# Third Strassen–Winograd pair in the down projection, with on-chip buffers rebalanced and the branch merge raised in priority

A Trainium2 kernel in Tile, reviewed for correctness before it was run.

## The reference

~~~python
import jax, jax.numpy as jnp
from jax import lax
import numpy as np
D_MODEL = 2048
BATCH = 1
SEQ = 256
DEPTH = 1
MEM_LEN = 256
CONV_DIM = D_MODEL // 2
CONV_KERNEL = 31
SCONV_DIM = D_MODEL // 2
SCONV_KERNEL = 3
XATTN_DIM = D_MODEL // 2
XATTN_HEADS = 4
XATTN_HEAD_DIM = XATTN_DIM // XATTN_HEADS
N_BRANCH = 3
D_FF = 4 * D_MODEL
EPS = 1e-6
IN_SIZES = (CONV_DIM, CONV_DIM, SCONV_DIM, SCONV_DIM, SCONV_DIM, XATTN_DIM, N_BRANCH * D_MODEL)
IN_DIM = int(sum(IN_SIZES))
IN_SPLITS = tuple(int(v) for v in np.cumsum(IN_SIZES)[:-1])
kernel_name = "hybrid_conformer_shortconv_memxattn_block"
def rms_norm(x, g):
    xf = x.astype(jnp.float32)
    y = xf * lax.rsqrt(jnp.mean(xf * xf, axis=-1, keepdims=True) + EPS)
    return (y * g.astype(jnp.float32)).astype(x.dtype)
def layer_norm(x, g, b):
    xf = x.astype(jnp.float32)
    mu = jnp.mean(xf, axis=-1, keepdims=True)
    var = jnp.mean(jnp.square(xf - mu), axis=-1, keepdims=True)
    y = (xf - mu) * lax.rsqrt(var + EPS)
    return (y * g.astype(jnp.float32) + b.astype(jnp.float32)).astype(x.dtype)
def causal_depthwise_conv(u, w):
    k, c = w.shape
    return lax.conv_general_dilated(
        u, w[:, None, :].astype(u.dtype),
        window_strides=(1,), padding=[(k - 1, 0)],
        dimension_numbers=("NWC", "WIO", "NWC"),
        feature_group_count=c)
def memory_cross_attention(q, mem_n, w_kv):
    b, s, _ = q.shape
    m = mem_n.shape[1]
    kv = mem_n @ w_kv
    k, v = jnp.split(kv, 2, axis=-1)
    qh = q.reshape(b, s, XATTN_HEADS, XATTN_HEAD_DIM)
    kh = k.reshape(b, m, XATTN_HEADS, XATTN_HEAD_DIM)
    vh = v.reshape(b, m, XATTN_HEADS, XATTN_HEAD_DIM)
    scale = XATTN_HEAD_DIM ** -0.5
    scores = jnp.einsum("bshd,bmhd->bhsm", qh, kh).astype(jnp.float32) * scale
    probs = jax.nn.softmax(scores, axis=-1).astype(v.dtype)
    o = jnp.einsum("bhsm,bmhd->bshd", probs, vh)
    return o.reshape(b, s, XATTN_DIM)
def hybrid_layer(x, mem, g_mix_pre, w_in, conv_a_w, conv_a_b, ln_a_g, ln_a_b, w_a_out,
                 conv_b_w, w_b_out, g_mem, w_kv, w_x_out, w_o, g_mix_post,
                 g_mlp_pre, w_up, w_down, g_mlp_post):
    b, s, d = x.shape
    h = rms_norm(x, g_mix_pre)
    proj = h @ w_in
    a_val, a_gate, sb, sc, sx, q, gates = jnp.split(proj, IN_SPLITS, axis=-1)
    a = a_val * jax.nn.sigmoid(a_gate)
    a = causal_depthwise_conv(a, conv_a_w) + conv_a_b
    a = jax.nn.silu(layer_norm(a, ln_a_g, ln_a_b))
    y_a = a @ w_a_out
    u = causal_depthwise_conv(sc * sx, conv_b_w)
    y_b = (sb * u) @ w_b_out
    mem_n = rms_norm(mem, g_mem)
    y_x = memory_cross_attention(q, mem_n, w_kv) @ w_x_out
    g = jax.nn.sigmoid(gates).reshape(b, s, N_BRANCH, d)
    merged = g[:, :, 0] * y_a + g[:, :, 1] * y_b + g[:, :, 2] * y_x
    x = x + rms_norm(merged @ w_o, g_mix_post)
    h = rms_norm(x, g_mlp_pre)
    f = jnp.square(jax.nn.relu(h @ w_up)) @ w_down
    x = x + rms_norm(f, g_mlp_post)
    return x
def setup_inputs(seed: int = 0) -> dict:
    key = jax.random.key(seed)
    ks = jax.random.split(key, 24)
    f32 = jnp.float32
    def nrm(k, shape, scale):
        return jax.random.normal(k, shape, f32) * scale
    def gain(k, shape):
        return 1.0 + 0.02 * jax.random.normal(k, shape, f32)
    L, D = DEPTH, D_MODEL
    return {
        "x": nrm(ks[0], (BATCH, SEQ, D), 1.0),
        "mem": nrm(ks[1], (BATCH, MEM_LEN, D), 1.0),
        "g_mix_pre": gain(ks[2], (L, D)),
        "w_in": nrm(ks[3], (L, D, IN_DIM), D ** -0.5),
        "conv_a_w": nrm(ks[4], (L, CONV_KERNEL, CONV_DIM), CONV_KERNEL ** -0.5),
        "conv_a_b": nrm(ks[5], (L, CONV_DIM), 0.02),
        "ln_a_g": gain(ks[6], (L, CONV_DIM)),
        "ln_a_b": nrm(ks[7], (L, CONV_DIM), 0.02),
        "w_a_out": nrm(ks[8], (L, CONV_DIM, D), CONV_DIM ** -0.5),
        "conv_b_w": nrm(ks[9], (L, SCONV_KERNEL, SCONV_DIM), SCONV_KERNEL ** -0.5),
        "w_b_out": nrm(ks[10], (L, SCONV_DIM, D), SCONV_DIM ** -0.5),
        "g_mem": gain(ks[11], (L, D)),
        "w_kv": nrm(ks[12], (L, D, 2 * XATTN_DIM), D ** -0.5),
        "w_x_out": nrm(ks[13], (L, XATTN_DIM, D), XATTN_DIM ** -0.5),
        "w_o": nrm(ks[14], (L, D, D), D ** -0.5),
        "g_mix_post": gain(ks[15], (L, D)),
        "g_mlp_pre": gain(ks[16], (L, D)),
        "w_up": nrm(ks[17], (L, D, D_FF), D ** -0.5),
        "w_down": nrm(ks[18], (L, D_FF, D), D_FF ** -0.5),
        "g_mlp_post": gain(ks[19], (L, D)),
    }
def reference(x, mem, g_mix_pre, w_in, conv_a_w, conv_a_b, ln_a_g, ln_a_b, w_a_out,
              conv_b_w, w_b_out, g_mem, w_kv, w_x_out, w_o, g_mix_post,
              g_mlp_pre, w_up, w_down, g_mlp_post):
    for l in range(DEPTH):
        x = hybrid_layer(x, mem, g_mix_pre[l], w_in[l], conv_a_w[l], conv_a_b[l],
                         ln_a_g[l], ln_a_b[l], w_a_out[l], conv_b_w[l], w_b_out[l],
                         g_mem[l], w_kv[l], w_x_out[l], w_o[l], g_mix_post[l],
                         g_mlp_pre[l], w_up[l], w_down[l], g_mlp_post[l])
    return x
_drawn_inputs = setup_inputs
def setup_inputs(seed=0):
    import zlib
    import numpy as np
    out = dict(_drawn_inputs(seed))
    spreads = {}
    factors = {'conv_a_b': 3.23,
     'ln_a_g': 28.102,
     'ln_a_b': 30.125,
     'g_mem': 8.0,
     'g_mix_post': 3.691,
     'g_mlp_pre': 13.712,
     'g_mlp_post': 18.513}
    for name, (base, spread) in spreads.items():
        noise = np.random.default_rng([zlib.crc32(name.encode()), seed]).standard_normal(out[name].shape)
        drawn = base * np.exp(spread * noise) if base else spread * noise
        out[name] = __import__('jax').numpy.asarray(drawn.astype(out[name].dtype))
    for name, factor in factors.items():
        out[name] = (out[name] * factor).astype(out[name].dtype)
    return out
~~~

## The kernel before

This version passed the check below.

~~~python
from contextlib import ExitStack
import concourse.bass as bass
import concourse.tile as tile
from concourse import mybir
from concourse.masks import make_identity
from concourse._compat import with_exitstack
F32 = mybir.dt.float32
F32R = mybir.dt.float32r
BF16 = mybir.dt.bfloat16
AF = mybir.ActivationFunctionType
ALU = mybir.AluOpType
AX = mybir.AxisListType
P = 128
D = 2048
T = 256
KD = D // P
CH = 1024
NH = 4
HD = 256
FF = 8192
EPS = 1e-6
KA = 31
KB = 3
NC5 = 512
QS = HD ** -0.5
C_AV, C_AG, C_SB, C_SC, C_SX, C_Q, C_G = 0, 1024, 2048, 3072, 4096, 5120, 6144
V_MIX, V_MEM, V_MLP = 0, 16, 32
V_CAB, V_LNG, V_LNB = 48, 56, 64
V_CBW = 72
V_CAW = 96
V_N = 96 + KA * 8
TAPS = 3
X_PAIRS = ((0, 8), (1, 9), (2, 10))
GATES = ((0, 3), (2, 3), (0, 3))
O_PAIRS = ((0, 4), (1, 5), (2, 6))
D_PAIRS = ((0, 4), (1, 5))
TQ = ((0, 0), (1, 0), (0, 1), (1, 1))
LOOK = 4
PRIO = 400
RAW = 6
@with_exitstack
def tile_hybrid_block(ctx, tc, x, head, xT, mem, memT, vecs, w_in, w_a_out, w_b_out, w_kv, w_x_out, w_o,
                      g_mix_post, w_up, w_down, g_mlp_post, out):
    nc = tc.nc
    const = ctx.enter_context(tc.tile_pool(name="const", bufs=1))
    wp = ctx.enter_context(tc.tile_pool(name="wp", bufs=2))
    big = ctx.enter_context(tc.tile_pool(name="big", bufs=13))
    sm = ctx.enter_context(tc.tile_pool(name="sm", bufs=2))
    dram = ctx.enter_context(tc.tile_pool(name="dram", bufs=1, space=bass.MemoryType.DRAM))
    ps = ctx.enter_context(tc.tile_pool(name="ps", bufs=8, space=bass.MemoryType.PSUM))
    uid = [0]
    def name(p):
        uid[0] += 1
        return f"{p}_{uid[0]}"
    def bank():
        return ps.tile([P, 512], F32, tag="bank", name=name("bank"))
    def t8(shape, dt=F32):
        return big.tile(shape, dt, tag="t8", name=name("t8"))
    def t1k(cols=T, bufs=6):
        return sm.tile([P, cols], F32, tag=f"t{cols}", name=name("s"), bufs=bufs)
    def tiny(cols, bufs=12):
        return sm.tile([P, cols], F32, tag=f"tiny{cols}", name=name("y"), bufs=bufs)
    def mm(o, a, b, start, stop):
        nc.tensor.matmul(o, a, b, start=start, stop=stop)
    units = []
    ready = []
    pace = [None]
    def plan(w, row0, col0, nk=KD, sizes=None, gain=None):
        k = 0
        got = []
        for s in sizes or [2] * (nk // 2):
            units.append((w, row0 + k * P, col0, s, None if gain is None else gain + k))
            got.append((len(units) - 1, k, s))
            k += s
        return got
    def plan_rows(w, row0, col0, nk, pairs=(), lead=2, hold=0):
        taken = [k for p in pairs for k in p]
        rows = [("row", k, None) for k in range(nk) if k not in taken]
        parts = [(4 * j + at, what, k, j) for j, (k0, k1) in enumerate(pairs)
                 for what, k, at in (("first", k0, 0), ("second", k1, 1), ("outer", k0, 4.5), ("inner", k0, 6.5))]
        parts = [p[1:] for p in sorted(parts)]
        order, among = rows[:lead], rows[lead:-1]
        for n, p in enumerate(parts):
            while n >= hold and among and (len(among) - 0.5) * (len(parts) - hold) >= (len(rows) - 1 - lead) * (len(parts) - n):
                order.append(among.pop(0))
            order.append(p)
        got = []
        for what, k, j in order + among + rows[-1:]:
            units.append((w, row0 + k * P, col0, (what, j), None))
            got.append((what, k, j, len(units) - 1))
        return got, pairs
    held = {}
    def row_tiles():
        return (wp.tile([P, 2, NC5], F32R, tag="wh", name=name("wh"), bufs=5),
                wp.tile([P, 2, NC5], F32R, tag="wl", name=name("wl"), bufs=5))
    def fetch_row(w, r0, c0, what, j):
        part = slice(0, 2)
        if what == "inner":
            raw = held.pop(("first", j))
            del held["second", j]
        else:
            raw = wp.tile([P, 2, NC5], F32, tag="raw", name=name("raw"), bufs=RAW)
        if what == "outer":
            a, b = held["first", j], held["second", j]
            nc.vector.tensor_tensor(raw[:, 0], a[:, 1], b[:, 0], ALU.add)
            nc.vector.tensor_tensor(raw[:, 1], raw[:, 0], b[:, 1], ALU.add)
        elif what != "inner":
            nc.sync.dma_start(raw, w[r0:r0 + P, c0:c0 + 2 * NC5].rearrange("p (c n) -> p c n", c=2))
            held[what, j] = raw
            if what == "first":
                part = slice(1, 2)
        h, l = row_tiles()
        nc.scalar.copy(h[:, part], raw[:, part])
        pace[0] = nc.vector.tensor_tensor(l[:, part], raw[:, part], h[:, part].bitcast(F32), ALU.subtract).ins
        if what == "first":
            nc.gpsimd.dma_start(raw[:, 1], raw[:, 0], accum_op=ALU.add)
        elif what == "second":
            nc.gpsimd.dma_start(held["first", j][:, 0], raw[:, 0], accum_op=ALU.add)
        ready.append([(h[:, q], l[:, q]) for q in range(2)])
    def fetch_next():
        w, r0, c0, s, gain = units[len(ready)]
        if isinstance(s, tuple):
            return fetch_row(w, r0, c0, *s)
        raw = wp.tile([P, s, NC5], F32, tag="raw", name=name("raw"), bufs=RAW)
        nc.sync.dma_start(raw, w[r0:r0 + s * P, c0:c0 + NC5].rearrange("(k p) n -> p k n", p=P))
        h = wp.tile([P, s, NC5], F32R, tag="wh", name=name("wh"), bufs=5)
        l = wp.tile([P, s, NC5], F32R, tag="wl", name=name("wl"), bufs=5)
        if gain is None:
            nc.scalar.copy(h, raw)
            pace[0] = nc.vector.tensor_tensor(l, raw, h.bitcast(F32), ALU.subtract).ins
        else:
            for j in range(s):
                g = vec[:, gain + j:gain + j + 1]
                nc.scalar.mul(h[:, j, :], raw[:, j, :], g)
                pace[0] = nc.vector.scalar_tensor_tensor(l[:, j, :], raw[:, j, :], g, h[:, j, :].bitcast(F32),
                                                         ALU.mult, ALU.subtract).ins
        parts = [(h[:, j, :], l[:, j, :]) for j in range(s)]
        ready.append(parts)
    def fetch(upto):
        with tc.high_priority(offset=PRIO):
            while len(ready) <= min(upto, len(units) - 1):
                fetch_next()
    taps = []
    steps = []
    def between(ntaps=TAPS):
        if steps:
            steps.pop(0)()
        with tc.issue_after(pace[0]):
            for _ in range(min(ntaps, len(taps))):
                taps.pop(0)()
    def soon():
        return tc.high_priority(offset=2 * PRIO)
    def drain():
        while steps:
            steps.pop(0)()
    def in_unit(u):
        fetch(u + LOOK)
        return ready[u]
    def mm_channels(acc, k0, nk, parts, act, low_first, ts=None):
        lo = 0 if ts is None else ts.start
        both = [b.rearrange("p (h t) -> p h t", h=2) for b in acc]
        both = both if ts is None else [b[:, :, ts] for b in both]
        acts = [act(k0 + j) if ts is None else act(k0 + j)[:, :, ts] for j in range(len(parts))]
        def high():
            for j, (wh, wl) in enumerate(parts):
                for c in range(4):
                    mm(both[c], wh[:, c * P:(c + 1) * P], acts[j], k0 + j == 0 and lo == 0, k0 + j == nk - 1)
        def low():
            for j, (wh, wl) in enumerate(parts):
                for c in range(4):
                    mm(both[c][:, 0], wl[:, c * P:(c + 1) * P], acts[j][:, 0], False, False)
        for part in (low, high) if low_first else (high, low):
            part()
    def channels_first(group, act, nk=KD, late=None):
        acc = [bank() for _ in range(4)]
        turn = {u: (len(group) - n) % 2 == 1 for n, (u, k0, s) in enumerate(group)}
        turn[group[0][0]] = False
        lists = [group]
        if late is not None:
            lag = len(late) // 2
            lists = [group[lag:]]
            for t in range(2):
                for u, k0, s in group[:lag]:
                    w = in_unit(u)
                    mm_channels(acc, k0, nk, w, act, turn[u], slice(t * P, (t + 1) * P))
                    late.pop(0)()
        for u, k0, s in lists[0]:
            w = in_unit(u)
            mm_channels(acc, k0, nk, w, act, turn[u])
            if (k0 + s) % 4 == 0:
                between()
        return acc
    def mm_tokens(b, t, k, nk, wh, wl, a, cs=slice(0, NC5)):
        ts = slice(t * P, (t + 1) * P)
        b = b[:, :cs.stop - cs.start]
        mm(b, a[:, 0, ts], wh[:, cs], k == 0, False)
        mm(b, a[:, 0, ts], wl[:, cs], False, False)
        mm(b, a[:, 1, ts], wh[:, cs], False, k == nk - 1)
    def tokens_first(group, act, nk=KD, late=None, fine=False):
        acc = [bank() for _ in range(3 if fine else 2)]
        parts = [[(acc[0], slice(0, NC5))], [(acc[1], slice(0, NC5))]]
        if fine:
            parts[1] = [(acc[1], slice(0, T)), (acc[2], slice(T, NC5))]
        def do(group, t, parts):
            for u, k0, s in group:
                w = in_unit(u)
                for j in range(s):
                    for b, cs in parts:
                        mm_tokens(b, t, k0 + j, nk, *w[j], act(k0 + j), cs)
        for unit in group if late is None else group[:-4]:
            u, k0, s = unit
            w = in_unit(u)
            for j in range(s):
                for t in range(2):
                    for b, cs in parts[t]:
                        mm_tokens(b, t, k0 + j, nk, *w[j], act(k0 + j), cs)
            if (k0 + s) % 4 == 0:
                between()
        if late is not None:
            for t in range(2):
                do(group[-4:-2], t, parts[t])
                late.pop(0)(acc)
                for part in parts[t]:
                    do(group[-2:], t, [part])
                    late.pop(0)(acc)
        return acc
    def block(rows, act, forms=None, gathered=None):
        todo = []
        rows, pairs = rows
        def tile_of(k, t):
            return lambda: [act(k)[:, i, t * P:(t + 1) * P] for i in range(2)]
        def form(j, i):
            return lambda: [f[:, j, i, :] for f in forms]
        for what, k, j, u in rows:
            if what == "row":
                todo += [(u, f"C{t + 1}{2 - q}", tile_of(k, t), q) for t, q in TQ]
            elif what == "first":
                todo.append((u, "P1", tile_of(k, 0), 1))
            elif what == "second":
                todo += [(u, "C11", tile_of(k, 0), 1), (u, "C12", form(j, 3), 0)]
            elif what == "outer":
                todo += [(u, "P6", form(j, 1), 0), (u, "C21", tile_of(pairs[j][1], 1), 1)]
            else:
                todo += [(u, "Q5", form(j, 0), 1), (u, "P7", form(j, 2), 0)]
        todo[:8] = sorted(todo[:8], key=lambda x: x[1])
        last = {x[1]: i for i, x in enumerate(todo)}
        end = max((i for c, i in last.items() if c[0] != "C"), default=None)
        acc = {}
        for i, (u, c, a, q) in enumerate(todo):
            wh, wl = in_unit(u)[q]
            ah, al = a()
            first = c not in acc
            if first:
                acc[c] = bank()
            mm(acc[c], ah, wh, first, False)
            mm(acc[c], ah, wl, False, False)
            mm(acc[c], al, wh, False, i == last[c])
            if i == end:
                with soon():
                    gathered(acc)
            if i % 8 == 7:
                between()
        return acc
    def t512():
        return sm.tile([P, NC5], F32, tag="u512", name=name("u"), bufs=3)
    def gather(acc, sums):
        p1, u2 = sums(0, 1), t512()
        nc.scalar.copy(p1, acc["P1"])
        nc.vector.tensor_tensor(u2, acc["P6"], p1, ALU.add)
        nc.vector.tensor_tensor(sums(1, 1), acc["P7"], u2, ALU.add)
        nc.vector.tensor_tensor(sums(0, 0), acc["Q5"], u2, ALU.subtract)
        nc.vector.tensor_tensor(sums(1, 0), acc["Q5"], sums(1, 1), ALU.subtract)
    def gather_add(acc, sums):
        p1, u3 = t512(), t512()
        nc.scalar.copy(p1, acc["P1"])
        nc.vector.tensor_tensor(sums(0, 1), acc["P1"], sums(0, 1), ALU.add)
        nc.vector.tensor_tensor(p1, acc["P6"], p1, ALU.add)
        nc.vector.tensor_tensor(u3, acc["P7"], p1, ALU.add)
        nc.vector.tensor_tensor(p1, acc["Q5"], p1, ALU.subtract)
        nc.vector.tensor_tensor(sums(1, 1), sums(1, 1), u3, ALU.add)
        nc.vector.tensor_tensor(u3, acc["Q5"], u3, ALU.subtract)
        nc.vector.tensor_tensor(sums(0, 0), sums(0, 0), p1, ALU.add)
        nc.vector.tensor_tensor(sums(1, 0), sums(1, 0), u3, ALU.add)
    def halves(b, dst):
        t = t1k()
        nc.scalar.copy(t, b[:, T:])
        nc.vector.tensor_tensor(dst, b[:, :T], t, ALU.add)
    def split(src, dst_h, dst_l):
        nc.scalar.copy(dst_h, src)
        nc.vector.tensor_tensor(dst_l, src, dst_h.bitcast(F32), ALU.subtract)
    def pair(tiles):
        return lambda k: tiles[k // 4][:, k % 4]
    g_gate, g_y, g_up, g_dn = {}, {}, {}, {}
    g_q = [plan(w_in, 0, C_Q + i * NC5, sizes=[1, 1] + [2] * 7 if i == 0 else None) for i in range(2)]
    g_k, g_v, g_ag, g_av = [None] * 2, [None] * 2, [None] * 2, [None] * 2
    def plan_conformer(i):
        g_ag[i] = plan(w_in, 0, C_AG + i * NC5)
        g_av[i] = plan(w_in, 0, C_AV + i * NC5)
    plan_conformer(0)
    plan_conformer(1)
    for i in range(2):
        g_k[i] = plan(w_kv, 0, i * NC5)
        g_v[i] = plan(w_kv, 0, CH + i * NC5)
    def lagged(b, w):
        for n in range(2):
            g_gate[b, n] = plan_rows(w_in, 0, C_G + b * D + n * 2 * NC5, KD, X_PAIRS[:GATES[b][n]])
            g_y[b, n] = plan_rows(w, 0, n * 2 * NC5, 8)
    g_sc, g_sx, g_sb = [], [], []
    lagged(2, w_x_out)
    for i in range(2):
        g_sc.append(plan(w_in, 0, C_SC + i * NC5))
        g_sx.append(plan(w_in, 0, C_SX + i * NC5))
        g_sb.append(plan(w_in, 0, C_SB + i * NC5))
    lagged(1, w_b_out)
    lagged(0, w_a_out)
    g_o = [plan_rows(w_o, 0, 0, KD, O_PAIRS, hold=5), None] + [plan(w_o, 0, n * NC5) for n in (2, 3)]
    for blk in range(4):
        for g in range(4):
            g_up[blk, g] = plan(w_up, 0, blk * D + g * NC5, gain=V_MLP)
        for n in range(2):
            if blk < 3 or n == 0:
                g_dn[blk, n] = plan_rows(w_down, blk * D, n * 2 * NC5, KD, D_PAIRS, lead=4)
    for n in (2, 3):
        g_dn[3, n] = plan(w_down, 3 * D, n * NC5)
    vec = const.tile([P, V_N], F32, name="vec")
    ones = const.tile([P, P], F32, name="ones")
    nc.vector.memset(ones, 1.0)
    warm = const.tile([P, 1], F32, name="warm")
    nc.scalar.activation(warm, ones[:, 0:1], AF.Square)
    raws = {}
    def load_T(src, goff, tiles, k0, n):
        if src is head:
            both = t8([P, 1 + T])
            nc.sync.dma_start(both, head)
            raw = both[:, 1:].rearrange("p (k t) -> p k t", k=1)
        else:
            raw = t8([P, n, T])
            nc.sync.dma_start(raw, src[k0 * P:(k0 + n) * P, :].rearrange("(k p) t -> p k t", p=P))
        raws.setdefault(goff, []).append(raw)
        if k0 % 4 == 0:
            tiles.append(t8([P, 4, 2, T], F32R))
        for j in range(n):
            k = k0 + j
            g = both[:, 0:1] if src is head else vec[:, goff + k:goff + k + 1]
            hl = tiles[k // 4][:, k % 4]
            nc.scalar.mul(hl[:, 0, :], raw[:, j, :], g)
            nc.vector.scalar_tensor_tensor(hl[:, 1, :], raw[:, j, :], g, hl[:, 0, :].bitcast(F32),
                                           ALU.mult, ALU.subtract)
    xt, mt = [], []
    load_T(head, V_MIX, xt, 0, 1)
    fetch_next()
    nc.sync.dma_start(vec[:, :V_CAB], vecs[:, :V_CAB])
    fetch_next()
    for k0, n, nf in ((1, 3, 1), (4, 4, 2), (8, 4, 2), (12, 4, 2)):
        load_T(xT, V_MIX, xt, k0, n)
        for _ in range(nf):
            fetch_next()
    xg, mg = pair(xt), pair(mt)
    nc.sync.dma_start(vec[:, V_CAB:], vecs[:, V_CAB:])
    ident = const.tile([P, P], F32, name="ident")
    make_identity(nc, ident)
    mhalf = const.tile([P, 2], F32, name="mhalf")
    nc.gpsimd.memset(mhalf, -0.5)
    mean = [None]
    def rsqrt_mean(ssq, n, cols=2):
        v = tiny(cols)
        mean[0] = nc.vector.tensor_scalar(v, ssq, 1.0 / n, EPS, ALU.mult, ALU.add).ins
        r = tiny(cols)
        nc.gpsimd.tensor_tensor(r, v, mhalf[:, :cols], ALU.pow)
        return r
    def over_partitions(r, dst):
        b = bank()
        for t in range(2):
            dg = t1k(P, bufs=2)
            nc.vector.tensor_scalar(dg, ident, r[:, t:t + 1], None, ALU.mult)
            mm(b[:, t * P:(t + 1) * P], ones, dg, t == 0, t == 1)
        nc.vector.tensor_copy(dst, b[:, :T])
    def square_sum(goff, j, acc):
        raw = raws[goff][j]
        nc.scalar.activation(raw, raw, AF.Square)
        d = t1k() if j else acc
        nc.vector.tensor_reduce(d, raw.rearrange("p k t -> p t k"), AX.X, ALU.add)
        if j:
            nc.vector.tensor_tensor(acc, acc, d, ALU.add)
    def token_rsqrt(acc, n):
        b = bank()
        for t in range(2):
            mm(b[:, t:t + 1], acc[:, t * P:(t + 1) * P], ones[:, 0:1], t == 0, t == 1)
        return rsqrt_mean(b[:, 0:2], n)
    qt, kt, vt, oT, r_of = [None] * 2, [None] * 2, [None] * 2, [None] * 2, {}
    rx_bc = const.tile([P, T], F32, name="rx_bc")
    rm_bc = const.tile([P, T], F32, name="rm_bc")
    qsc = const.tile([P, 2], F32, name="qsc")
    nqsc = const.tile([P, 2], F32, name="nqsc")
    def queries(i, banks):
        qt[i] = t8([P, 4, 2, T], F32R)
        for c, b in enumerate(banks):
            s = t1k()
            halves(b, s)
            split(s, qt[i][:, c, 0, :], qt[i][:, c, 1, :])
    def keys(i, banks):
        kt[i] = t8([P, 4, 2, T], F32R)
        for c, b in enumerate(banks):
            s = t1k()
            halves(b, s)
            s2 = t1k()
            nc.vector.tensor_tensor(s2, s, rm_bc, ALU.mult)
            split(s2, kt[i][:, c, 0, :], kt[i][:, c, 1, :])
    def values(i, banks):
        vt[i] = v = t8([P, 2, 2, NC5], F32R)
        rm = r_of["m"]
        for m_, b in enumerate(banks):
            nc.scalar.mul(v[:, m_, 0, :], b, rm[:, m_:m_ + 1])
            nc.vector.scalar_tensor_tensor(v[:, m_, 1, :], b, rm[:, m_:m_ + 1], v[:, m_, 0, :].bitcast(F32),
                                           ALU.mult, ALU.subtract)
    def stats_x():
        r_of["x"] = rx = token_rsqrt(rx_bc, D)
        nc.vector.tensor_scalar(qsc, rx, QS, None, ALU.mult)
        nc.vector.tensor_scalar(nqsc, rx, -QS, None, ALU.mult)
    def stats_m():
        r_of["m"] = token_rsqrt(rm_bc, D)
    def attention(i, hd):
        st = {}
        def scores():
            sc = bank()
            for t in range(2):
                ts = slice(t * P, (t + 1) * P)
                o = sc[:, t * T:(t + 1) * T]
                for c in range(2):
                    q, kk = qt[i][:, 2 * hd + c], kt[i][:, 2 * hd + c]
                    mm(o, q[:, 0, ts], kk[:, 0], t == 0 and c == 0, False)
                    mm(o, q[:, 0, ts], kk[:, 1], False, False)
                    mm(o, q[:, 1, ts], kk[:, 0], False, t == 1 and c == 1)
            mx = tiny(2)
            nc.vector.tensor_reduce(mx, sc.rearrange("p (t m) -> p t m", t=2), AX.X, ALU.max)
            nb = tiny(2)
            nc.vector.tensor_tensor(nb, mx, nqsc, ALU.mult)
            st["pr"] = pr = t1k(2 * T, bufs=2)
            z = tiny(2)
            for t in range(2):
                nc.scalar.activation(pr[:, t * T:(t + 1) * T], sc[:, t * T:(t + 1) * T], AF.Exp,
                                     bias=nb[:, t:t + 1], scale=qsc[:, t:t + 1], accum_out=z[:, t:t + 1])
            rz = tiny(2)
            nc.vector.reciprocal(rz, z)
            for t in range(2):
                nc.vector.tensor_scalar(pr[:, t * T:(t + 1) * T], pr[:, t * T:(t + 1) * T], rz[:, t:t + 1], None,
                                        ALU.mult)
        def turn():
            pT = bank()
            for t in range(2):
                for m_ in range(2):
                    nc.tensor.transpose(pT[:, m_ * T + t * P:m_ * T + (t + 1) * P],
                                        st["pr"][:, t * T + m_ * P:t * T + (m_ + 1) * P], ident)
            st["pt"] = pt = sm.tile([P, 2, 2, T], F32R, tag="pt", name=name("pt"), bufs=1)
            split(pT.rearrange("p (m t) -> p m t", m=2), pt[:, :, 0, :], pt[:, :, 1, :])
        def mix():
            pt, v = st["pt"], vt[i]
            if hd == 0:
                oT[i] = t8([P, 4, 2, T], F32R)
            banks = []
            for c in range(2):
                b = bank()
                cs = slice((2 * hd + c) * P, (2 * hd + c + 1) * P)
                mm(b, v[:, 0, 0, cs], pt[:, 0], True, False)
                mm(b[:, :T], v[:, 0, 1, cs], pt[:, 0, 0], False, False)
                mm(b[:, :T], v[:, 1, 1, cs], pt[:, 1, 0], False, False)
                mm(b, v[:, 1, 0, cs], pt[:, 1], False, True)
                banks.append(b)
            for c, b in enumerate(banks):
                s = t1k()
                halves(b, s)
                split(s, oT[i][:, 2 * hd + c, 0, :], oT[i][:, 2 * hd + c, 1, :])
        return scores, turn, mix
    a_pad = big.tile([P, 8, KA - 1 + T], F32, tag="apad", name="a_pad", bufs=1)
    nc.gpsimd.memset(a_pad[:, :, 0:KA - 1], 0.0)
    conv = t8([P, 8, T])
    def tap(c, k):
        w = vec[:, V_CAW + k * 8 + c:V_CAW + k * 8 + c + 1]
        src = a_pad[:, c, k:k + T]
        if k == 0:
            nc.vector.tensor_scalar(conv[:, c, :], src, w, vec[:, V_CAB + c:V_CAB + c + 1], ALU.mult, ALU.add)
        else:
            nc.vector.scalar_tensor_tensor(conv[:, c, :], src, w, conv[:, c, :], ALU.mult, ALU.add)
    def conformer_in(i):
        sg = t8([P, 4, T])
        for c, b in enumerate(channels_first(g_ag[i], xg)):
            s = t1k()
            halves(b, s)
            nc.vector.tensor_tensor(s, s, rx_bc, ALU.mult)
            nc.scalar.activation(s, s, AF.Sigmoid)
            nc.vector.tensor_tensor(sg[:, c, :], s, rx_bc, ALU.mult)
        for c, b in enumerate(channels_first(g_av[i], xg)):
            s = t1k()
            halves(b, s)
            nc.vector.tensor_tensor(a_pad[:, i * 4 + c, KA - 1:], s, sg[:, c, :], ALU.mult)
        taps.extend(lambda c=c, k=k: tap(c, k) for k in range(KA) for c in range(4 * i, 4 * i + 4))
    def mem_part(k):
        load_T(memT, V_MEM, mt, 4 * k, 4)
    def sq_x(*parts):
        for j in parts:
            square_sum(V_MIX, j, rx_bc)
    def sq_m(j):
        square_sum(V_MEM, j, rm_bc)
    queries(0, channels_first(g_q[0], xg))
    steps += [lambda: sq_x(0, 1), lambda: sq_x(2, 3), lambda: sq_x(4), stats_x, lambda: over_partitions(r_of["x"], rx_bc),
              lambda: mem_part(0), lambda: mem_part(1), lambda: mem_part(2), lambda: mem_part(3),
              lambda: sq_m(0), lambda: sq_m(1), lambda: sq_m(2), lambda: sq_m(3), stats_m,
              lambda: over_partitions(r_of["m"], rm_bc)]
    queries(1, channels_first(g_q[1], xg))
    conformer_in(0)
    conformer_in(1)
    drain()
    keys(0, channels_first(g_k[0], mg))
    values(0, tokens_first(g_v[0], mg))
    a0, a1 = attention(0, 0), attention(0, 1)
    steps += [lambda: None, a0[0], a1[0], a0[1], a0[2], a1[1], a1[2]]
    keys(1, channels_first(g_k[1], mg))
    values(1, tokens_first(g_v[1], mg))
    drain()
    a0, a1 = attention(1, 0), attention(1, 1)
    steps += [lambda: None, a0[0], a1[0], a0[1], a0[2], a1[1], a1[2]]
    m = [None, None]
    def quarter_sums(tiles, pairs, into):
        n = len(pairs)
        f = t8([P, n, 4, P])
        both = t8([P, 2, n, T])
        for i in range(2):
            k = pairs[0][i]
            hl = tiles[k // 4][:, k % 4:k % 4 + n]
            nc.vector.tensor_tensor(both[:, i], hl[:, :, 0, :].bitcast(F32), hl[:, :, 1, :].bitcast(F32), ALU.add)
        a11, a21, a12, a22 = (both[:, i, :, t * P:(t + 1) * P] for i in range(2) for t in range(2))
        nc.vector.tensor_tensor(f[:, :, 0, :], a21, a22, ALU.subtract)
        nc.vector.tensor_tensor(f[:, :, 1, :], f[:, :, 0, :], a11, ALU.subtract)
        nc.vector.tensor_tensor(f[:, :, 2, :], a11, a21, ALU.subtract)
        nc.vector.tensor_tensor(f[:, :, 3, :], a12, f[:, :, 1, :], ALU.add)
        fh, fl = t8([P, n, 4, P], F32R), t8([P, n, 4, P], F32R)
        split(f, fh, fl)
        into.extend([fh, fl])
    xf, of = [], []
    def gates(b, n):
        s = t8([P, 2, 2, NC5])
        acc = block(g_gate[b, n], xg, xf, lambda acc: gather(acc, lambda t, q: s[:, t, q, :]))
        with soon():
            for t, q in TQ:
                src = acc[f"C{t + 1}{2 - q}"]
                if GATES[b][n]:
                    nc.vector.tensor_tensor(s[:, t, q, :], src, s[:, t, q, :], ALU.add)
                    src = s[:, t, q, :]
                nc.scalar.activation(s[:, t, q, :], src, AF.Sigmoid, scale=r_of["x"][:, t:t + 1])
        return s
    def out_of(b, n, act, s):
        acc = block(g_y[b, n], act)
        if b == 2:
            m[n] = t8([P, 2, 2, NC5])
        for t, q in TQ:
            y, mn, sn = acc[f"C{t + 1}{2 - q}"], m[n][:, q, t, :], s[:, t, q, :]
            if b == 2:
                nc.vector.tensor_tensor(mn, y, sn, ALU.mult)
            else:
                nc.vector.tensor_tensor(sn, y, sn, ALU.mult)
                nc.vector.tensor_tensor(mn, mn, sn, ALU.add)
    def branch(b, act, behind=lambda n: None, amid=lambda n: None):
        for n in range(2):
            s = gates(b, n)
            if n == 0:
                drain()
            amid(n)
            out_of(b, n, act, s)
            behind(2 * n)
            behind(2 * n + 1)
    steps.append(lambda: quarter_sums(xt, X_PAIRS, xf))
    branch(2, pair(oT))
    uT = [None, None]
    for i in range(2):
        cx = t8([P, 4, KB - 1 + T])
        nc.gpsimd.memset(cx[:, :, 0:KB - 1], 0.0)
        for c, b in enumerate(channels_first(g_sc[i], xg)):
            s = t1k()
            halves(b, s)
            nc.vector.tensor_tensor(cx[:, c, KB - 1:], s, rx_bc, ALU.mult)
        for c, b in enumerate(channels_first(g_sx[i], xg)):
            s = t1k()
            halves(b, s)
            nc.vector.tensor_tensor(s, s, rx_bc, ALU.mult)
            nc.vector.tensor_tensor(cx[:, c, KB - 1:], cx[:, c, KB - 1:], s, ALU.mult)
        u = t8([P, 4, T])
        for c in range(4):
            for k in range(KB):
                w = vec[:, V_CBW + k * 8 + i * 4 + c:V_CBW + k * 8 + i * 4 + c + 1]
                if k == 0:
                    nc.vector.tensor_scalar(u[:, c, :], cx[:, c, 0:T], w, None, ALU.mult)
                else:
                    nc.vector.scalar_tensor_tensor(u[:, c, :], cx[:, c, k:k + T], w, u[:, c, :], ALU.mult, ALU.add)
            nc.vector.tensor_tensor(u[:, c, :], u[:, c, :], rx_bc, ALU.mult)
        banks = channels_first(g_sb[i], xg)
        uT[i] = t8([P, 4, 2, T], F32R)
        for c, b in enumerate(banks):
            s = t1k()
            halves(b, s)
            nc.vector.tensor_tensor(s, s, u[:, c, :], ALU.mult)
            split(s, uT[i][:, c, 0, :], uT[i][:, c, 1, :])
    aT = [None, None]
    ln = {}
    def every_channel(v):
        return v.rearrange("p (o t) -> p o t", o=1).broadcast_to([P, 8, T])
    def channel_sum(src):
        ln["s"] = s = t1k()
        nc.vector.tensor_reduce(s, src.rearrange("p c t -> p t c"), AX.X, ALU.add)
    def ln_mean():
        b = bank()
        mm(b[:, :T], ones, ln["s"], True, True)
        mu = t1k()
        nc.vector.tensor_scalar(mu, b[:, :T], 1.0 / CH, None, ALU.mult)
        nc.vector.tensor_tensor(conv, conv, every_channel(mu), ALU.subtract)
    def ln_square():
        sq = t8([P, 8, T])
        nc.scalar.activation(sq, conv, AF.Square)
        channel_sum(sq)
    def ln_var():
        ln["r"] = token_rsqrt(ln["s"], CH)
    def ln_scale():
        bc = t1k()
        over_partitions(ln["r"], bc)
        nc.vector.tensor_tensor(conv, conv, every_channel(bc), ALU.mult)
    def swish():
        sg = t8([P, 8, T])
        for c in range(8):
            g, bb = vec[:, V_LNG + c:V_LNG + c + 1], vec[:, V_LNB + c:V_LNB + c + 1]
            nc.scalar.activation(sg[:, c, :], conv[:, c, :], AF.Sigmoid, bias=bb, scale=g)
            nc.vector.tensor_scalar(conv[:, c, :], conv[:, c, :], g, bb, ALU.mult, ALU.add)
        nc.vector.tensor_tensor(conv, conv, sg, ALU.mult)
    def ln_out(i):
        aT[i] = t8([P, 4, 2, T], F32R)
        split(conv[:, i * 4:(i + 1) * 4, :], aT[i][:, :, 0, :], aT[i][:, :, 1, :])
    branch(1, pair(uT))
    while taps:
        taps.pop(0)()
    steps += [lambda: channel_sum(conv), ln_mean, ln_square, ln_var, ln_scale, swish, lambda: ln_out(0),
              lambda: ln_out(1)]
    merged = [None] * 4
    def turn_merged(n):
        mtile = t8([P, 4, 2, T], F32R)
        for j in range(2):
            b = bank()
            bv = b.rearrange("p (k t) -> p k t", k=2)
            for k in range(2):
                for t in range(2):
                    nc.tensor.transpose(bv[:, k, t * P:(t + 1) * P],
                                        m[n // 2][:, n % 2, t, (2 * j + k) * P:(2 * j + k + 1) * P], ident)
            split(bv, mtile[:, 2 * j:2 * j + 2, 0, :], mtile[:, 2 * j:2 * j + 2, 1, :])
        merged[n] = mtile
    def sums_for_o(n):
        if n == 1:
            steps.append(lambda: quarter_sums(merged, O_PAIRS, of))
    branch(0, lambda k: pair(aT)(k), behind=lambda n: steps.append(lambda: turn_merged(n)), amid=sums_for_o)
    xr, x2 = [], []
    gp = a_pad.rearrange("p c t -> p (c t)")[:, :D]
    nc.sync.dma_start(gp, g_mix_post.partition_broadcast(P))
    for t in range(2):
        xr.append(t8([P, D]))
        nc.sync.dma_start(xr[t], x[t * P:(t + 1) * P, :])
        x2.append(t8([P, D]))
    sso = [const.tile([P, 4], F32, name=f"sso{t}") for t in range(2)]
    ss2 = [const.tile([P, 4], F32, name=f"ss2{t}") for t in range(2)]
    ssf = [const.tile([P, 4 + t], F32, name=f"ssf{t}") for t in range(2)]
    def junk():
        return sm.tile([P, NC5], BF16, tag="junk", name=name("junk"), bufs=2)
    def after_o(n, t, b):
        ns = slice(n * NC5, (n + 1) * NC5)
        nc.scalar.activation(junk(), b, AF.Square, accum_out=sso[t][:, n:n + 1])
        nc.vector.tensor_tensor(x2[t][:, ns], b, gp[:, ns], ALU.mult)
    def row_rsqrt(ss):
        q = tiny(1)
        nc.vector.tensor_reduce(q, ss, AX.X, ALU.add)
        return rsqrt_mean(q, D, cols=1)
    h2 = [t8([P, 4, 2, T], F32R) for _ in range(4)]
    def residual(t):
        ro = row_rsqrt(sso[t])
        for n in range(4):
            ns = slice(n * NC5, (n + 1) * NC5)
            nc.vector.scalar_tensor_tensor(x2[t][:, ns], x2[t][:, ns], ro, xr[t][:, ns], ALU.mult, ALU.add)
    def turn_x2(t, n):
        b = bank()
        bv = b.rearrange("p (k t) -> p k t", k=4)
        ts = slice(t * P, (t + 1) * P)
        for k in range(4):
            kk = n * 4 + k
            nc.tensor.transpose(bv[:, k, :], x2[t][:, kk * P:(kk + 1) * P], ident)
        with soon():
            split(bv, h2[n][:, :, 0, ts], h2[n][:, :, 1, ts])
    def o_part(t, q):
        return x2[t][:, q * NC5:(q + 1) * NC5]
    acc = block(g_o[0], pair(merged), of, lambda acc: gather(acc, o_part))
    for t, q in TQ:
        nc.vector.tensor_tensor(o_part(t, q), acc[f"C{t + 1}{2 - q}"], o_part(t, q), ALU.add)
        after_o(q, t, o_part(t, q))
    for t, b in enumerate(tokens_first(g_o[2], pair(merged))):
        after_o(2, t, b)
    drain()
    def o_0a(acc):
        pass
    def o_0b(acc):
        with soon():
            after_o(3, 0, acc[0])
            residual(0)
    def o_1a(acc):
        turn_x2(0, 0)
        turn_x2(0, 1)
    def o_1b(acc):
        with soon():
            after_o(3, 1, acc[1])
            residual(1)
        turn_x2(0, 2)
        turn_x2(0, 3)
    tokens_first(g_o[3], pair(merged), late=[o_0a, o_0b, o_1a, o_1b])
    turns = [lambda n=n: turn_x2(1, n) for n in range(4)]
    r2 = tiny(2)
    r2_bc = rm_bc
    def stats_2():
        for t in range(2):
            for n in range(4):
                ns = slice(n * NC5, (n + 1) * NC5)
                nc.scalar.activation(junk(), x2[t][:, ns], AF.Square, accum_out=ss2[t][:, n:n + 1])
            q = tiny(1)
            nc.vector.tensor_reduce(q, ss2[t], AX.X, ALU.add)
            v = tiny(1)
            nc.vector.tensor_scalar(v, q, 1.0 / D, EPS, ALU.mult, ALU.add)
            nc.gpsimd.tensor_tensor(r2[:, t:t + 1], v, mhalf[:, :1], ALU.pow)
    gq = a_pad.rearrange("p c t -> p (c t)")[:, :D]
    def load_gq():
        nc.sync.dma_start(gq, g_mlp_post.partition_broadcast(P))
    x2_kept = [dram.tile([P, D], F32, tag=f"x2{t}", name=f"x2_kept{t}") for t in range(2)]
    def keep_x2():
        for t in range(2):
            nc.sync.dma_start(x2_kept[t], x2[t])
    late_rf = []
    acc2 = [t8([P, D]) for _ in range(2)]
    def after_down(blk, n, t, b, c0=0, c1=NC5):
        b = b[:, :c1 - c0]
        ns = slice(n * NC5 + c0, n * NC5 + c1)
        nc.vector.tensor_tensor(acc2[t][:, ns], b, acc2[t][:, ns], ALU.add)
        if blk == 3:
            j = n + (c0 > 0)
            nc.scalar.activation(junk()[:, c0:c1], acc2[t][:, ns], AF.Square, accum_out=ssf[t][:, j:j + 1])
            nc.vector.tensor_tensor(res[t][:, ns], acc2[t][:, ns], gq[:, ns], ALU.mult)
    def finish(t, rf, c0, c1):
        ns = slice(c0, c1)
        nc.vector.scalar_tensor_tensor(res[t][:, ns], res[t][:, ns], rf, x2[t][:, ns], ALU.mult, ALU.add)
        nc.sync.dma_start(out[t * P:(t + 1) * P, ns], res[t][:, ns])
    def down_sums(fd, j, qa, qb):
        s = t512().rearrange("p (i t) -> p i t", i=4)
        nc.vector.tensor_tensor(s[:, 0, :], qa[:, P:], qb[:, P:], ALU.subtract)
        nc.vector.tensor_tensor(s[:, 1, :], s[:, 0, :], qa[:, :P], ALU.subtract)
        nc.vector.tensor_tensor(s[:, 2, :], qa[:, :P], qa[:, P:], ALU.subtract)
        nc.vector.tensor_tensor(s[:, 3, :], qb[:, :P], s[:, 1, :], ALU.add)
        split(s, fd[:, 0, j], fd[:, 1, j])
    for blk in range(4):
        f, kept = [], []
        fd = t8([P, 2, len(D_PAIRS), 4, P], F32R)
        for g in range(4):
            first = blk == 0 and g == 0
            if first:
                steps += [stats_2, lambda: over_partitions(r2, r2_bc), keep_x2, load_gq]
            banks = channels_first(g_up[blk, g], pair(h2),
                                   late=turns if first else None)
            ft = t8([P, 4, 2, T], F32R)
            for c, b in enumerate(banks):
                s = t1k()
                halves(b, s)
                nc.vector.scalar_tensor_tensor(s, s, 0.0, r2_bc, ALU.max, ALU.mult)
                paired = c < len(D_PAIRS)
                q = (sm.tile([P, T], F32, tag="kept", name=name("q"), bufs=len(D_PAIRS)) if g == 0 and paired else t1k())
                nc.vector.tensor_tensor(q, s, s, ALU.mult)
                split(q, ft[:, c, 0, :], ft[:, c, 1, :])
                if g == 0 and paired:
                    kept.append(q)
                elif g == 1 and paired:
                    down_sums(fd, c, kept[c], q)
            f.append(ft)
        if blk == 3:
            res = [t8([P, D]) for _ in range(2)]
            for t in range(2):
                x2[t] = t8([P, D])
                nc.sync.dma_start(x2[t], x2_kept[t])
        forms = [fd[:, i] for i in range(2)]
        for n in range(2 if blk < 3 else 1):
            def part(t, q):
                return acc2[t][:, (2 * n + q) * NC5:(2 * n + q + 1) * NC5]
            acc = block(g_dn[blk, n], pair(f), forms,
                        lambda acc: gather(acc, part) if blk == 0 else gather_add(acc, part))
            for t, q in TQ:
                after_down(blk, 2 * n + q, t, acc[f"C{t + 1}{2 - q}"])
        for n in (2, 3) if blk == 3 else ():
            if n == 3:
                def none(acc):
                    pass
                def d_0(acc):
                    after_down(3, 3, 0, acc[0])
                    rf = row_rsqrt(ssf[0])
                    for n in range(3):
                        finish(0, rf, n * NC5, (n + 1) * NC5)
                    late_rf.append(rf)
                def d_1a(acc):
                    after_down(3, 3, 1, acc[1], 0, T)
                def d_1(acc):
                    after_down(3, 3, 1, acc[2], T, NC5)
                    rf = row_rsqrt(ssf[1])
                    with tc.issue_after(mean[0]):
                        finish(0, late_rf[0], 3 * NC5, D)
                    for c0, c1 in ((0, 256), (256, 768), (768, 1408), (1408, D)):
                        finish(1, rf, c0, c1)
                tokens_first(g_dn[blk, n], pair(f), late=[none, d_0, none, d_1a, d_1], fine=True)
            else:
                for t, b in enumerate(tokens_first(g_dn[blk, n], pair(f))):
                    after_down(blk, n, t, b)
def _layout(inputs):
    import numpy as np
    def arr(n):
        return np.asarray(inputs[n])
    def cols(v):
        return v.reshape(-1, P).T
    x, mem = arr("x")[0], arr("mem")[0]
    caw, cbw = arr("conv_a_w")[0], arr("conv_b_w")[0]
    vecs = np.concatenate(
        [cols(arr("g_mix_pre")[0]), cols(arr("g_mem")[0]), cols(arr("g_mlp_pre")[0]), cols(arr("conv_a_b")[0]),
         cols(arr("ln_a_g")[0]), cols(arr("ln_a_b")[0]), cols(cbw), cols(caw)], axis=1)
    head = np.concatenate([arr("g_mix_pre")[0][:P, None], x.T[:P]], axis=1)
    arrays = {"x": x, "head": head, "xT": x.T, "mem": mem, "memT": mem.T, "vecs": vecs}
    for n in ("w_in", "w_a_out", "w_b_out", "w_kv", "w_x_out", "w_o", "g_mix_post", "w_up", "w_down", "g_mlp_post"):
        arrays[n] = arr(n)[0]
    return {f"in_{n}": np.ascontiguousarray(a) for n, a in arrays.items()}
def kernel(**inputs):
    import concourse.bacc as bacc
    from concourse.bass_utils import run_bass_kernel_spmd
    arrays = _layout(inputs)
    nc = bacc.Bacc("TRN2", target_bir_lowering=False, num_devices=1)
    args = [nc.dram_tensor(n, a.shape, mybir.dt.from_np(a.dtype), kind="ExternalInput").ap()
            for n, a in arrays.items()]
    args.append(nc.dram_tensor("out_0", (T, D), F32, kind="ExternalOutput").ap())
    with tile.TileContext(nc) as tc:
        tile_hybrid_block(tc, *args)
    r = run_bass_kernel_spmd(nc, [arrays], core_ids=[0])
    return r.results[0]["out_0"].reshape(1, T, D)
~~~

## The change

The down projection already replaces two pairs of contraction tiles with seven-product Strassen–Winograd forms; this version does so for a third pair, saving TensorE work in every block of the MLP. The activation forms no longer fit one 8 KiB slot, so the high and low parts become two tiles. One 2 KiB scratch buffer is dropped from `u512` to pay for the extra `kept` tile. The gate-times-branch merge also runs under `soon()`, so that PSUM banks are handed back earlier.

~~~diff
--- before.py
+++ after.py
@@ -32,9 +32,9 @@
 TAPS = 3
 X_PAIRS = ((0, 8), (1, 9), (2, 10))
 GATES = ((0, 3), (2, 3), (0, 3))
 O_PAIRS = ((0, 4), (1, 5), (2, 6))
-D_PAIRS = ((0, 4), (1, 5))
+D_PAIRS = ((0, 4), (1, 5), (2, 6))
 TQ = ((0, 0), (1, 0), (0, 1), (1, 1))
 LOOK = 4
 PRIO = 400
 RAW = 6
@@ -261,9 +261,9 @@
             if i % 8 == 7:
                 between()
         return acc
     def t512():
-        return sm.tile([P, NC5], F32, tag="u512", name=name("u"), bufs=3)
+        return sm.tile([P, NC5], F32, tag="u512", name=name("u"), bufs=2)
     def gather(acc, sums):
         p1, u2 = sums(0, 1), t512()
         nc.scalar.copy(p1, acc["P1"])
         nc.vector.tensor_tensor(u2, acc["P6"], p1, ALU.add)
@@ -551,15 +551,16 @@
     def out_of(b, n, act, s):
         acc = block(g_y[b, n], act)
         if b == 2:
             m[n] = t8([P, 2, 2, NC5])
-        for t, q in TQ:
-            y, mn, sn = acc[f"C{t + 1}{2 - q}"], m[n][:, q, t, :], s[:, t, q, :]
-            if b == 2:
-                nc.vector.tensor_tensor(mn, y, sn, ALU.mult)
-            else:
-                nc.vector.tensor_tensor(sn, y, sn, ALU.mult)
-                nc.vector.tensor_tensor(mn, mn, sn, ALU.add)
+        with soon():
+            for t, q in TQ:
+                y, mn, sn = acc[f"C{t + 1}{2 - q}"], m[n][:, q, t, :], s[:, t, q, :]
+                if b == 2:
+                    nc.vector.tensor_tensor(mn, y, sn, ALU.mult)
+                else:
+                    nc.vector.tensor_tensor(sn, y, sn, ALU.mult)
+                    nc.vector.tensor_tensor(mn, mn, sn, ALU.add)
     def branch(b, act, behind=lambda n: None, amid=lambda n: None):
         for n in range(2):
             s = gates(b, n)
             if n == 0:
@@ -752,12 +753,12 @@
         nc.vector.tensor_tensor(s[:, 0, :], qa[:, P:], qb[:, P:], ALU.subtract)
         nc.vector.tensor_tensor(s[:, 1, :], s[:, 0, :], qa[:, :P], ALU.subtract)
         nc.vector.tensor_tensor(s[:, 2, :], qa[:, :P], qa[:, P:], ALU.subtract)
         nc.vector.tensor_tensor(s[:, 3, :], qb[:, :P], s[:, 1, :], ALU.add)
-        split(s, fd[:, 0, j], fd[:, 1, j])
+        split(s, fd[0][:, j], fd[1][:, j])
     for blk in range(4):
         f, kept = [], []
-        fd = t8([P, 2, len(D_PAIRS), 4, P], F32R)
+        fd = [t8([P, len(D_PAIRS), 4, P], F32R) for _ in range(2)]
         for g in range(4):
             first = blk == 0 and g == 0
             if first:
                 steps += [stats_2, lambda: over_partitions(r2, r2_bc), keep_x2, load_gq]
@@ -781,13 +782,12 @@
             res = [t8([P, D]) for _ in range(2)]
             for t in range(2):
                 x2[t] = t8([P, D])
                 nc.sync.dma_start(x2[t], x2_kept[t])
-        forms = [fd[:, i] for i in range(2)]
         for n in range(2 if blk < 3 else 1):
             def part(t, q):
                 return acc2[t][:, (2 * n + q) * NC5:(2 * n + q + 1) * NC5]
-            acc = block(g_dn[blk, n], pair(f), forms,
+            acc = block(g_dn[blk, n], pair(f), fd,
                         lambda acc: gather(acc, part) if blk == 0 else gather_add(acc, part))
             for t, q in TQ:
                 after_down(blk, 2 * n + q, t, acc[f"C{t + 1}{2 - q}"])
         for n in (2, 3) if blk == 3 else ():
~~~

## The check

The check is the build for the chip, then a run in the instruction-level simulator with its race detector on. The run must end, and the outputs must be finite and agree with the reference within bounds. The ways it can end:

A. it passes
B. a data race: two accesses to the same memory (SBUF, PSUM or DRAM) that nothing orders, a PSUM bank conflict among them
C. a semaphore race: a wait that different increments can meet, or an increment or clear that is not ordered with a wait and can change what the wait sees
D. deadlock or hang: instructions wait on each other for ever, whether the build finds the cycle, the simulator stops, or the run times out
E. NaN or inf turns up in an output or on the way
F. wrong values: finite, but they differ from the reference by more than the check allows
G. a read of memory that was never written or still holds another tile's data, or an access out of bounds
H. the build refuses the kernel: no space, an operand or instruction that the hardware rules do not allow, or a check of the builder such as low-precision accumulation
I. the chip stops the program with an error

## The review, before the run

**SBUF space.** `fd` becomes two tiles of `[P, 3, 4, P]`, which is 3·4·128·4 = 6144 B each. They go into the `t8` tag, whose slot is already 8192 B. `kept` grows from 2 to 3 KiB and `u512` shrinks from 6 to 4 KiB, so the total falls by 1 KiB per partition.

**`t8` slots (13), in code order.**
- Block 0: the third step, `keep_x2`, is popped before the first `ft` is written. The live set is then `h2` 4, `ft` 4, `fd` 2 and, from the first `gather`, `acc2` 2, which makes 12.
- Blocks 1 and 2: the same 12. The previous block's `f` and `fd` have had their last reads by then in code order.
- Block 3 after the ups: `h2` is dead. `acc2` 2, `ft` 4, `fd` 2, `x2` 2 and `res` 2 make 12.

First writes follow code order (`ft0`, `ft1`, `fd[0]`, `fd[1]`, `ft2`, `ft3`), so a write that waits for a slot waits only on earlier work.

**`u512` with `bufs=2`.** This is the place that deserves the least trust. `gather` takes one tile, `down_sums` takes one per call, and `gather_add` holds `p1` and `u3` together, which is exactly two. All of them are called one after another, never nested. The third `down_sums` waits for the first one's `split`, which needs only `fd` slots. Those wait on the previous block's down projection, whose `gather` or `gather_add` comes earlier in the `u512` order. There is no cycle.

**`raw` slots (6).** With three pairs, `lead=4` and `hold=0`, `plan_rows` gives r3 r7 r8 r9 F0 S0 r10 F1 O0 r11 S1 I0 r12 F2 O1 S2 r13 I1 O2 r14 I2 r15. A first raw lives until its inner unit and a second raw until its outer unit. The peak is 4, at O0 (F0, S0, F1, O0), at O1 and at r13. `held` is emptied by I2, before the next group reuses the same `j`.

**`wh`/`wl` (5).** The sorted first eight entries fetch unit u0+5 while u0 is still needed. That fetch waits for matmuls which do not depend on it. The first two units were plain rows before the change and still are.

**PSUM.** A paired block opens C11, C12, C21, C22, P1, P6, Q5 and P7. The Trainium skill's PSUM page gives eight 2 KiB banks, so this uses all of them, as it did with two pairs. `steps` and `taps` are empty by the down projections: three steps go in the first up group and the fourth in the next. No ninth bank is requested inside a block. `gather` runs after I2, with only r15's C products left.

**Forms and indices.** `paired = c < len(D_PAIRS)` covers c = 0, 1, 2. Pair j = (c, 4+c) matches `kept[c]` from g = 0 and `q` from g = 1, and `pair(f)` maps k = 2 and 6 to `f[0][:, 2]` and `f[1][:, 2]`. The signs in `down_sums` agree with `quarter_sums`. `f[:, j, i, :]` over the list `fd` gives `[P, P]`, the same layout as `xf` and `of`. All three `j` are written in both tiles before a form is read. The unwritten half of a "first" unit's `h` and `l` is never used, because P1 takes q = 1.

**Accumulating DMAs.** The third pair repeats the existing read and write pattern on tracked tiles. The gates and the output projection already run three pairs this way.

**`soon()` in `out_of`.** It changes priority only. Data dependencies and the order of first writes stay, so `m[n]` still comes after `quarter_sums`. Each VectorE operation there has at most one PSUM input, within that page's limit.

**Numerics.** One more pair in eight uses the Winograd sums, still with the three-term high/low product and fp32 accumulation. The error grows slightly, and the other projections already accept three pairs.

Chances: A 93%, B 1%, C 0.5%, D 2.5%, E 0.3%, F 1.5%, G 0.5%, H 0.6%, I 0.1%.

Forecast: A.

## The result

The version passed the check. It also gave the right result on a Trainium2 chip.

## An earlier try

An earlier version of this change deadlocked:

~~~text
DeadlockException: Deadlock detected!
Tile bank_1335_7140 (needed by I-7141, InstMatmult from kernel.py::648) is waiting for a slot of tag 'bank' of pool 'ps' (bufs=8); all of that tag's slots are held by bank_1292_6977, bank_1296_6991, bank_1297_6998, bank_1298_7005, bank_1302_7019, bank_1311_7050, bank_1321_7091, bank_1322_7095.
Tile wh_1359_7278 (needed by I-7280, InstTensorCopy from kernel.py::129) is waiting for a slot of tag 'wh' of pool 'wp' (bufs=5); all of that tag's slots are held by wh_1341_7184, wh_1346_7212, wh_1349_7230, wh_1352_7242, wh_1355_7260.
Tile raw_1382_7402 (needed by I-7403, InstDMACopy from kernel.py::125) is waiting for a slot of tag 'raw' of pool 'wp' (bufs=6); all of that tag's slots are held by raw_1358_7276, raw_1361_7294, raw_1364_7312, raw_1373_7348, raw_1376_7366, raw_1379_7384.
If the tiles on a line above must be live at the same time, raise bufs= for their tag or give some of them another tag.
  line 840, in kernel: with tile.TileContext(nc) as tc:
~~~

From that version to this one:

~~~diff
--- before.py
+++ after.py
@@ -313,7 +313,7 @@
         g_sb.append(plan(w_in, 0, C_SB + i * NC5))
     lagged(1, w_b_out)
     lagged(0, w_a_out)
-    g_o = [plan_rows(w_o, 0, 0, KD, O_PAIRS, hold=8), None] + [plan(w_o, 0, n * NC5) for n in (2, 3)]
+    g_o = [plan_rows(w_o, 0, 0, KD, O_PAIRS, hold=5), None] + [plan(w_o, 0, n * NC5) for n in (2, 3)]
     for blk in range(4):
         for g in range(4):
             g_up[blk, g] = plan(w_up, 0, blk * D + g * NC5, gain=V_MLP)
@@ -552,13 +552,14 @@
         acc = block(g_y[b, n], act)
         if b == 2:
             m[n] = t8([P, 2, 2, NC5])
-        for t, q in TQ:
-            y, mn, sn = acc[f"C{t + 1}{2 - q}"], m[n][:, q, t, :], s[:, t, q, :]
-            if b == 2:
-                nc.vector.tensor_tensor(mn, y, sn, ALU.mult)
-            else:
-                nc.vector.tensor_tensor(sn, y, sn, ALU.mult)
-                nc.vector.tensor_tensor(mn, mn, sn, ALU.add)
+        with soon():
+            for t, q in TQ:
+                y, mn, sn = acc[f"C{t + 1}{2 - q}"], m[n][:, q, t, :], s[:, t, q, :]
+                if b == 2:
+                    nc.vector.tensor_tensor(mn, y, sn, ALU.mult)
+                else:
+                    nc.vector.tensor_tensor(sn, y, sn, ALU.mult)
+                    nc.vector.tensor_tensor(mn, mn, sn, ALU.add)
     def branch(b, act, behind=lambda n: None, amid=lambda n: None):
         for n in range(2):
             s = gates(b, n)
@@ -690,7 +691,6 @@
             split(bv, h2[n][:, :, 0, ts], h2[n][:, :, 1, ts])
     def o_part(t, q):
         return x2[t][:, q * NC5:(q + 1) * NC5]
-    steps.insert(0, lambda: None)
     acc = block(g_o[0], pair(merged), of, lambda acc: gather(acc, o_part))
     for t, q in TQ:
         nc.vector.tensor_tensor(o_part(t, q), acc[f"C{t + 1}{2 - q}"], o_part(t, q), ALU.add)
~~~

## Which parts matter

Each of these was run through the same check:

- the change without its part at lines 36 to 36 (from `D_PAIRS = ((0, 4), (1, 5))`) of the kernel before: passed the check
- the change without its part at lines 265 to 265 (from `return sm.tile([P, NC5], F32, tag="u512", name=name("u"), bufs=3)`) of the kernel before: was refused by the build ("ValueError: Not enough space for pool "sm" with 26.75 kb per partition, max_allocated=0 in MemoryType.SB. There was 26.25 kb per partition left /   Pool allocated at kernel.py:48 /   line 841, in kernel: tile_hybrid_block(tc, *args)")
- the change without its part at lines 555 to 561 (from `for t, q in TQ:`) of the kernel before: passed the check

## Why

**The earlier try locates the most fragile point.** It differed in `hold=8`, in `steps.insert(0, lambda: None)` before the output projection, and in having no `soon()` in `out_of`. It deadlocked with the same third `D_PAIRS` entry. The fault lay in the output projection's `block(g_o[0], ...)`, where `between()` pops `turn_merged(2)` and `turn_merged(3)` after every eighth product.

**Counting products in the earlier try.**
- Rows r3 and r7 give eight products and open C11, C12, C21 and C22. The inserted no-op used up the first `between()`.
- F0, S0, F1, O0 and S1 bring the count to 16, with P1 and P6 open. The second `between()` ran `turn_merged(2)`.
- I0 opened Q5 and P7, so all eight banks were accumulators. F2, O1 and S2 brought the count to 23.
- The first product of r8 was the 24th, so `turn_merged(3)` then asked for another bank.

**The tile numbers fit this count.** Fetching a row takes three names, and an "inner" unit takes two. From C11 = 1292 this gives 1296, 1297 and 1298 for the other C banks, 1302 for P1, 1311 for P6, 1321 for Q5 and 1322 for P7. The next bank asked for by `turn_merged(3)` is 1335, the waiter in the report.

**Waiter and holders in code order.** All eight holders were first written before `bank_1335_7140`. Its transposes feed `merged[3]`, which r12 to r15 read, and the C banks stay live until r15.

The P and Q banks wait for `gather`. Its first write to `x2` comes after `turn_merged(3)`'s `mtile` in the `t8` order, which is the likely reason that they too stayed held. The report has no `t8` line, so that step is inferred. The `wh` and `raw` waiters come later in code and are consequences.

**Why this version holds there.** Without the no-op, `turn_merged(2)` runs with four accumulators open and `turn_merged(3)` with six. Each turn takes two banks, so a turn's own banks and the open accumulators come to at most eight. I0 then opens Q5 and P7 in the slots that the turns' `split` calls free. `hold=5` places r8 after I0, at product 19, when both turns have been traced; the first sixteen products, and so the places of the turns, are the same under `hold=8`. Keeping the no-op with `hold=5` would again put the second turn at product 24, with eight open (not run).

**Down projection.** A three-pair block also opens all eight banks. There `steps` and `taps` are empty, so `between()` claims nothing.

**SBUF.** With `bufs=3` on `u512` the build refused: the pool needed 26.75 kb and 26.25 kb was left. Two buffers take 4 KiB where three take 6 KiB, which saves 2 KiB and gives 24.75 kb. `gather_add` holds `p1` and `u3` together, so two is also the minimum. With one, `u3` would need the slot that its own input `p1` still holds (not run).

**`fd` as two tiles.** Each part is 6144 B and fits the 8192 B `t8` slot. A single tile would be 12288 B and would enlarge all 13 slots by 4 KiB, or 52 KiB, far more than the room left (not run).

**Numbers.** `kept[c]` and `q` for c = 0, 1, 2 are k = c and 4 + c, matching `D_PAIRS`. `fd[0][:, j]` and `fd[1][:, j]` keep the high and low order that `block` unpacks.

**What is not settled.** The version without `soon()` passed, so that part is not needed to pass this check. Dropping the no-op and changing `hold` were never run apart. The error margin is not shown, only that the check passed.

## On a chip

A simulator pass leaves open hardware state such as PSUM accumulate bits left by an earlier kernel; the Trainium skill's PSUM page says these persist across executes, and here each accumulator's first matmul passes `start` true. For this version a right result on a Trainium2 chip is reported, which agrees with this but does not cover every state an earlier kernel could leave.

## The review in hindsight

The forecast was right. The deciding steps were the count of `t8` slots, the finding that two `u512` tiles are exactly what `gather_add` needs, and the bank count for the down projection. The build refusal with three buffers confirms that, with the other tags as printed, the smaller `u512` was necessary and not merely tidy.

One real gap remains. "No ninth bank is requested inside a block" holds for the down projections that the paragraph discusses. It was not checked for `gates(0, 1)` or the output projection, where `turn_merged` takes banks inside a paired block. In the output projection the two turns fall at four and six open accumulators, which leaves the two banks that each turn takes. Counting `between()` calls against `acc[c] = bank()` there would have shown the margin. The change leaves those row orders and steps alone, so the verdict did not suffer.

The review also rated `u512` as least worthy of trust. The runs show its two-buffer form passing, and the only deadlock shown arose over PSUM banks.

## What to carry to other kernels

When work that needs a PSUM bank is interleaved into a group of long-lived accumulators, count the open accumulators at the exact product where it is popped. One extra no-op step moved a transpose from six open banks to eight, and the version that had it, which also had another row order and no `soon()` in the merge, deadlocked in the build. When a pool is near full, work out both the space that a smaller `bufs` saves and the most tiles of that tag that one routine holds at once.
